# A change to a kernel

A Trainium2 kernel in raw Bass for eight cores. Each change is traced through the code before it is run; then its result is given, and at the end why.

## The inputs

From the reference program:

~~~python
D_MODEL = 1024
BATCH = 8
SEQ = 2048
DEPTH = 4
DEC_BATCH = 128
DEC_SEQ = 1
PAST_LEN = 16384
PAGE_SIZE = 128
N_META = 16
D_CONV = D_MODEL
CONV_A_WIDTH = 3
CONV_A_GROUPS = 16
D_RNN = D_MODEL
RG_HEADS = 16
RG_HEAD_DIM = D_RNN // RG_HEADS
CONV_B_WIDTH = 4
RG_C = 8.0
D_FF = 2816
FFN_CONV_WIDTH = 3
EPS = 1e-6
D_IN = 3 * D_CONV + 2 * D_RNN + 2 * D_MODEL
kernel_name = "hybrid_shortconv_rglru_convffn_meta_step"
def setup_inputs(seed: int = 0) -> dict:
    key = jax.random.key(seed)
    ks = jax.random.split(key, 40)
    f32 = jnp.float32
    nrm = lambda k, shape, s: jax.random.normal(k, shape, f32) * s
    u = jax.random.uniform(ks[30], (DEPTH, D_RNN), f32, 0.9, 0.999)
    s = u ** (1.0 / RG_C)
    rg_lambda = jnp.log(s) - jnp.log1p(-s)
    return {
        "x_prompt": nrm(ks[0], (BATCH, SEQ, D_MODEL), 1.0),
        "x_sample": nrm(ks[1], (DEC_BATCH, DEC_SEQ, D_MODEL), 1.0),
        "state_conv_a": nrm(ks[2], (DEPTH, DEC_BATCH, CONV_A_WIDTH - 1, D_CONV), 1.0),
        "state_conv_b": nrm(ks[3], (DEPTH, DEC_BATCH, CONV_B_WIDTH - 1, D_RNN), 1.0),
        "state_rglru": nrm(ks[4], (DEPTH, DEC_BATCH, D_RNN), 0.5),
        "state_conv_ffn": nrm(ks[5], (DEPTH, DEC_BATCH, FFN_CONV_WIDTH - 1, D_FF), 1.0),
        "meta_tokens": nrm(ks[6], (N_META, D_MODEL), 1.0),
        "norm_mix": 1.0 + nrm(ks[7], (DEPTH, D_MODEL), 0.02),
        "norm_ffn": 1.0 + nrm(ks[8], (DEPTH, D_MODEL), 0.02),
        "norm_final": 1.0 + nrm(ks[9], (D_MODEL,), 0.02),
        "w_in": nrm(ks[10], (DEPTH, D_MODEL, D_IN), D_MODEL ** -0.5),
        "b_gate": nrm(ks[11], (DEPTH, 2 * D_MODEL), 0.02),
        "conv_a_w": nrm(ks[12], (DEPTH, CONV_A_WIDTH, D_CONV), CONV_A_WIDTH ** -0.5),
        "w_a_out": nrm(ks[13], (DEPTH, D_CONV, D_MODEL), D_CONV ** -0.5),
        "conv_b_w": nrm(ks[14], (DEPTH, CONV_B_WIDTH, D_RNN), CONV_B_WIDTH ** -0.5),
        "conv_b_b": nrm(ks[15], (DEPTH, D_RNN), 0.02),
        "rg_w_a": nrm(ks[16], (DEPTH, RG_HEADS, RG_HEAD_DIM, RG_HEAD_DIM), RG_HEAD_DIM ** -0.5),
        "rg_b_a": nrm(ks[17], (DEPTH, D_RNN), 0.02),
        "rg_w_x": nrm(ks[18], (DEPTH, RG_HEADS, RG_HEAD_DIM, RG_HEAD_DIM), RG_HEAD_DIM ** -0.5),
        "rg_b_x": nrm(ks[19], (DEPTH, D_RNN), 0.02),
        "rg_lambda": rg_lambda,
        "w_b_out": nrm(ks[20], (DEPTH, D_RNN, D_MODEL), D_RNN ** -0.5),
        "w_o": nrm(ks[21], (DEPTH, D_MODEL, D_MODEL), D_MODEL ** -0.5),
        "ffn_w_up": nrm(ks[22], (DEPTH, D_MODEL, D_FF), D_MODEL ** -0.5),
        "ffn_w_gate": nrm(ks[23], (DEPTH, D_MODEL, D_FF), D_MODEL ** -0.5),
        "ffn_conv_w": nrm(ks[24], (DEPTH, FFN_CONV_WIDTH, D_FF), FFN_CONV_WIDTH ** -0.5),
        "ffn_conv_b": nrm(ks[25], (DEPTH, D_FF), 0.02),
        "ffn_w_down": nrm(ks[26], (DEPTH, D_FF, D_MODEL), D_FF ** -0.5),
    }
~~~

## The kernel

This version passes the check below. Parts that the changes do not touch are left out, as marked.

~~~python
from contextlib import ExitStack
import numpy as np
import concourse.bass as bass
import concourse.mybir as mybir
from concourse.bass_utils import run_bass_kernel_spmd
F32 = mybir.dt.float32
BF16 = mybir.dt.bfloat16
AF = mybir.ActivationFunctionType
ALU = mybir.AluOpType
L = 4
D = 1024
DC = 8
DFF = 2816
FC = 22
DIN = 7168
NMETA = 16
SEQ = 2048
NS = 16
NTOK = NMETA + SEQ + NS
NG = 3
NU = L * NG
GT = 704
TILE = (352, 352, 336)
NPR = (704, 704, 656)
EPS = 1e-6
NV = 208
V_G1, V_G2, V_BG, V_CAW, V_CBW, V_CBB, V_RBA, V_RBX, V_LAM, V_FCW, V_FCB = (
    0, 8, 16, 32, 56, 88, 96, 104, 112, 120, 186)
def build_nc():
    nc = bass.Bass("TRN2", target_bir_lowering=False)
    def din(name, shape):
        return nc.dram_tensor(name, list(shape), F32, kind="ExternalInput").ap()
    def dout(name, shape):
        return nc.dram_tensor(name, list(shape), F32, kind="ExternalOutput").ap()
# ... lines 35 to 55 left out
    with ExitStack() as st:
        def sbt(name, shape, dt):
            return st.enter_context(nc.sbuf_tensor(name, list(shape), dt))
        def sem(name):
            return st.enter_context(nc.semaphore(name))
# ... lines 61 to 93 left out
        wm = sbt("wm", [128, 4 * 4096], BF16)
# ... lines 95 to 118 left out
        psa = st.enter_context(nc.psum_tensor("psa", [128, 8, 512], F32))
        UNITS = [(l, g) for l in range(L) for g in range(NG)]
        def nt_of(u):
            return TILE[u % NG]
        def wide(u):
            return 2 * TILE[u % NG]
        def bank(b, u):
            return psa[:, b, 0:nt_of(u)]
        def pair(p, u):
            return psa[:, 2 * p:2 * p + 2, 0:nt_of(u)]
        def two(ap):
            return ap.rearrange("p (t n) -> p t n", t=2)
        def xcols(u, c, t=None):
            g0 = (u % NG) * GT
            if t is None:
                return x_sb[:, c, g0:g0 + wide(u)]
            return x_sb[:, c, g0 + t * nt_of(u):g0 + (t + 1) * nt_of(u)]
        def tcols(u, t):
            return slice(t * nt_of(u), (t + 1) * nt_of(u))
# ... lines 138 to 143 left out
        d_R = [sem(f"d_R{j}") for j in range(4)]
        d_h = [sem("d_h0"), sem("d_h1")]
        d_sta, d_stb, d_sth, d_stf = (sem(n) for n in ("d_sta", "d_stb", "d_sth", "d_stf"))
        o_y, o_oa, o_ob, o_oh, o_of = (sem(n) for n in ("o_y", "o_oa", "o_ob", "o_oh", "o_of"))
        o_sha, o_shb, o_shf = (sem(n) for n in ("o_sha", "o_shb", "o_shf"))
        m_st, m_s2, m_g, m_x, m_C, m_h, m_B, m_r, m_i = (
            sem(n) for n in ("m_st", "m_s2", "m_g", "m_x", "m_C", "m_h", "m_B", "m_r", "m_i"))
        m_ma, m_mb, m_ya, m_yb, m_o, m_u, m_gt, m_dn = (
            sem(n) for n in ("m_ma", "m_mb", "m_ya", "m_yb", "m_o", "m_u", "m_gt", "m_dn"))
        a_pro, a_sq1, a_sq2, a_ln, a_rstd = (sem(n) for n in ("a_pro", "a_sq1", "a_sq2", "a_ln", "a_rstd"))
        a_G, a_xr, a_C, a_cb, a_ca, a_xcb, a_t, a_A, a_ti, a_M = (
            sem(n) for n in ("a_G", "a_xr", "a_C", "a_cb", "a_ca", "a_xcb", "a_t", "a_A", "a_ti", "a_M"))
        a_ga, a_gb, a_u, a_cf, a_si = (sem(n) for n in ("a_ga", "a_gb", "a_u", "a_cf", "a_si"))
        v_pro, v_c0, v_hn, v_ua, v_cb, v_ca, v_ya, v_M, v_B1, v_B2, v_H, v_yb = (
            sem(n) for n in ("v_pro", "v_c0", "v_hn", "v_ua", "v_cb", "v_ca", "v_ya", "v_M", "v_B1", "v_B2",
                             "v_H", "v_yb"))
        v_pa, v_pb, v_mix, v_xo, v_cf, v_zz, v_x6, v_ys, v_sum = (
            sem(n) for n in ("v_pa", "v_pb", "v_mix", "v_xo", "v_cf", "v_zz", "v_x6", "v_ys", "v_sum"))
        p_hb, p_ha, p_hf, p_sb, p_sa, p_sf, p_m1, p_y, p_ys, p_sh, p_hs, p_hist, p_ca, p_M, p_q = (
            sem(n) for n in ("p_hb", "p_ha", "p_hf", "p_sb", "p_sa", "p_sf", "p_m1", "p_y", "p_ys", "p_sh", "p_hs", "p_hist", "p_ca", "p_M", "p_q"))
        VPRO = 17
# ... lines 165 to 176 left out
        def whole_rank(u, kind):
            extra = sum(1 for w in range(NU - 1) if UNITS[w][0] == L - 1 and (w + 1 < u if kind == 1 else w < u))
            return (u if kind == 1 else u + 2) + extra
        def sq1_count(u, kind, j):
            return 4 * whole_rank(u, kind) + j + 1
        def sum_count(u, kind, j):
            return 9 * (whole_rank(u, kind) - 1) + (2 * j + 1 if j < 4 else 9)
        def last_taken(u, kind):
            return st_rank[(u, kind, 0)]
        def hn1_count(u):
            return 24 * u + 16
        def hn2_count(u, t):
            return 24 * u + 24 + 8 * t
        def steps(u, c, rows, per, extra=1):
            return per * (rows * u + c) + extra * (rows * (u // NG) + (c if u % NG == NG - 1 else 0))
        HIST = 13
        def hs_count(i):
            u, c = divmod(i, DC)
            return (u // NG) * 3 * DC + (3 * (c + 1) if u % NG == NG - 1 else 0)
        def squares2_rows(n):
            return [zz[:, FC - 2, 0:n], zz[:, FC - 1, 0:n], fine[:, 2, :].bitcast(BF16)[:, 0:n]]
        def squares2(u, o, t):
            return yab[:, (8 + o) * (GT // 2):(8 + o) * (GT // 2) + nt_of(u)]
        SEQ = (0, 1, 2, 3, 0, 1, 2, 3, 0, 1, 2, 3, 1, 2, 0, 1, 2, 0, 1, 2, 3)
        RP = [wm[:, 4096 * j:4096 * (j + 1)] for j in range(4)]
        SP = [wm[:, 8192 * j:8192 * j + 5120] for j in range(2)]
        HALF = [wm[:, 8192 * j + 5120:8192 * j + 5120 + FC * 128] for j in range(2)]
        def ring_value(u, k):
            return 16 * (SEQ.count(SEQ[k]) * u + SEQ[:k + 1].count(SEQ[k]))
        def w1_value(u, c):
            return 16 * (4 * u + c // 2 + 1)
        def last_down(o):
            value = 16 * (o // 4 + 1)
            j = (o % 4) // 2
            if o % 2 == 0:
                return HALF[j], d_h[j], 16 * 4 * (NU - 1) + value
            return SP[j][:, 0:FC * 128], d_S[j], 16 * 4 * NU + value
        with nc.Block() as block:
            @block.tensor
            def _(pe):
                def group(out, lhs, rhs, first=True, last=True):
                    ins = None
                    for k in range(len(lhs)):
                        ins = pe.matmul(out, lhs[k], rhs[k], start=(first and k == 0),
                                        stop=(last and k == len(lhs) - 1))
                    return ins
                def stats(b, u, t, sq):
                    group(bank(b, u), [ones_bf[:]] * DC, [sq[:, c, tcols(u, t)] for c in range(DC)]).then_inc(m_st, 1)
                def stats_of_halves(b, u, kind, t):
                    if t == 0:
                        pe.wait_ge(v_sum, sum_count(u, kind, 4))
                    group(bank(b, u), [ones_bf[:]] * 2, [halves[:, h, tcols(u, t)] for h in range(2)]).then_inc(m_st, 1)
                def both(p, u, W, src):
                    for t in range(2):
                        ins = group(bank(2 * p + t, u), [W(k) for k in range(DC)],
                                    [src[:, k, tcols(u, t)] for k in range(DC)])
                    return ins
                def down(u, o, p, place):
                    W6 = place.rearrange("p (kc j) -> p kc j", kc=FC)
                    for t in range(2):
                        ins = group(bank(2 * p + t, u), [W6[:, kk, :] for kk in range(FC)],
                                    [zz[:, kk, tcols(u, t)] for kk in range(FC)])
                    ins.then_inc(m_dn, 1)
                def mixers_front(u, c, W1):
                    i = DC * u + c
                    if u == 0:
                        pe.wait_ge(d_piece[c % 2], 16 * ((c + 1) // 2))
                    else:
                        pe.wait_ge(d_S[c % 2], w1_value(u, c))
                    if c == 0:
                        pe.wait_ge(v_hn, hn1_count(u))
                        pe.wait_ge(a_u, FC * u)
                        pe.wait_ge(a_ln, norm_rank[(u, 1, 1)] + 1)
                    else:
                        pe.wait_ge(v_ua, i)
                    both(0, u, W1(3), hn1).then_inc(m_x, 1)
                    if c == 0:
                        pe.wait_ge(v_zz, FC * u - 1 if u else 0)
                    else:
                        pe.wait_ge(a_t, i)
                    both(1, u, W1(4), hn1).then_inc(m_g, 1)
                    if u > 0:
                        pe.wait_ge(d_h[c % 2], 16 * (4 * (u - 1) + c // 2 + 1))
                        if c == 0:
                            pe.wait_ge(v_zz, FC * u)
                        else:
                            pe.wait_ge(a_ti, i)
                        down(u - 1, c, 2, HALF[c % 2])
                    if u == 0:
                        pe.wait_ge(d_S[c % 2], w1_value(0, c))
                        pe.wait_ge(a_xr, i + 1)
                        both(0, u, W1(2), hn1).then_inc(m_h, 1)
                    if c == 0:
                        pe.wait_ge(v_zz, FC * u)
                    else:
                        pe.wait_ge(v_ya, i)
                    both(3, u, W1(1), hn1).then_inc(m_C, 1)
                def heads(b, gate, u, c, t, swapped):
                    for h in range(2):
                        rows = slice(64 * h, 64 * h + 64)
                        to = 64 * (1 - h if swapped else h)
                        ins = pe.matmul(psa[to:to + 64, b, 0:nt_of(u)], rgw[rows, gate, c, rows], xcb[rows, tcols(u, t)],
                                        start=True, stop=True, tile_position=(64 * h, to))
                    return ins
                def idle(times):
                    for j in range(times):
                        pe.matmul(psa[:, 3, 0:128], ones_bf[:], ones_bf[:], start=True, stop=True)
                def first_chunk(W1):
                    def one(b, s, t, from_norm=False):
                        for k in range(DC):
                            if from_norm:
                                pe.wait_ge(v_hn, DC * t + k + 1)
                            ins = pe.matmul(bank(b, 0), W1(s)(k), hn1[:, k, tcols(0, t)], start=(k == 0), stop=(k == DC - 1))
                        return ins
                    idle(14)
                    pe.wait_ge(d_w0[0], 16)
                    pe.wait_ge(a_ln, 1)
                    for k in range(DC):
                        pe.wait_ge(v_hn, k + 1)
                        pe.matmul(bank(0, 0), W1(3)(k), hn1[:, k, tcols(0, 0)], start=(k == 0), stop=(k == DC - 1))
                        if k < DC - 1:
                            idle(2)
                    pe.wait_ge(a_sq1, 4)
                    stats(1, 0, 1, sq1)
                    pe.wait_ge(d_w0[1], 16)
                    one(2, 4, 0)
                    pe.wait_ge(d_w0[2], 16)
                    one(6, 1, 0)
                    one(4, 2, 0)
                    pe.wait_ge(a_ln, 2)
                    one(1, 3, 1, from_norm=True).then_inc(m_x, 1)
                    one(3, 4, 1).then_inc(m_g, 1)
                    one(7, 1, 1).then_inc(m_C, 1)
                    one(5, 2, 1).then_inc(m_h, 1)
                    pe.wait_ge(d_S[0], 16)
                    pe.wait_ge(a_C, 1)
                    both(3, 0, W1(0), hn1).then_inc(m_B, 1)
                def stage1(u):
                    l, g = UNITS[u]
                    for c in range(DC):
                        i = DC * u + c
                        v = SP[c % 2].rearrange("p (kc s j) -> p kc s j", kc=DC, s=5)
                        def W1(s):
                            return lambda k: v[:, k, s, :]
                        if u == 0 and c == 0:
                            first_chunk(W1)
                        else:
                            mixers_front(u, c, W1)
                        if u > 0:
                            pe.wait_ge(a_xr, i + 1)
                            both(0, u, W1(2), hn1).then_inc(m_h, 1)
                        if c == 0 and g == 0:
                            pe.wait_ge(d_rgw, 16 * (l + 1))
                        pe.wait_ge(a_xcb, i + 1)
                        pe.wait_ge(a_G, i + 1)
                        if u == 0:
                            for t in range(2):
                                ins = group(bank(2 + t, u), [rgw[:, 0, c, :]], [xcb[:, tcols(u, t)]])
                            ins.then_inc(m_r, 1)
                            if c > 0:
                                pe.wait_ge(a_ti, i)
                            else:
                                pe.wait_ge(v_ua, 1)
                            for t in range(2):
                                ins = group(bank(4 + t, u), [rgw[:, 1, c, :]], [xcb[:, tcols(u, t)]])
                            ins.then_inc(m_i, 1)
                        else:
                            pe.wait_ge(v_x6, DC * (u - 1) + c + 1)
                            for t in range(2):
                                r = heads(2 + t, 0, u, c, t, False)
                                ins = heads(4 + t, 1, u, c, t, True)
                            r.then_inc(m_r, 1)
                            ins.then_inc(m_i, 1)
                        if i > 0:
                            pe.wait_ge(a_C, i + 1)
                            both(3, u, W1(0), hn1).then_inc(m_B, 1)
                def stage2(u):
                    last_norm = u > 0 and UNITS[u - 1][0] == L - 1
                    def W2(m, s):
                        v = RP[SEQ[m]].rearrange("p (kc s j) -> p kc s j", kc=DC, s=4)
                        return lambda k: v[:, k, s, :]
                    def front(m):
                        i = DC * u + m
                        p = 0 if m == 0 else 2
                        pe.wait_ge(d_R[SEQ[m]], ring_value(u, m))
                        if m == 0:
                            pe.wait_ge(v_ua, DC * u + DC)
                        elif m == 1:
                            pe.wait_ge(a_ti, DC * u + DC)
                        else:
                            pe.wait_ge(a_ga, i)
                        both(p, u, W2(m, 2), hn1).then_inc(m_ma, 1)
                        if m == 0:
                            pe.wait_ge(a_t, DC * u + DC)
                        elif m == 1:
                            pe.wait_ge(v_ya, DC * u + DC)
                        else:
                            pe.wait_ge(a_gb, i)
                        both(p + 1, u, W2(m, 3), hn1).then_inc(m_mb, 1)
                    def back(m):
                        i = DC * u + m
                        if m == 0:
                            pe.wait_ge(a_ga, i + 1)
                            pe.wait_ge(v_ya, DC * u + DC)
                        else:
                            pe.wait_ge(v_pa, i)
                        if m == 4 and last_norm:
                            pe.wait_ge(a_ln, norm_rank[(u - 1, 3, 1)] + 1)
                        both(0, u, W2(m, 0), ya).then_inc(m_ya, 1)
                        if m == 0:
                            pe.wait_ge(a_gb, i + 1)
                            pe.wait_ge(v_yb, DC * u + DC)
                        else:
                            pe.wait_ge(v_pb, i)
                        both(1, u, W2(m, 1), yb).then_inc(m_yb, 1)
                    front(0)
                    for m in range(DC):
                        if m + 1 < DC:
                            front(m + 1)
                        back(m)
                        if m == 3 and last_norm:
                            pe.wait_ge(v_pa, DC * u + 4)
                            for t in range(2):
                                stats_of_halves(t, u - 1, 3, t)
                def stage3(u):
                    W3 = [RP[SEQ[k]].rearrange("p (kc j) -> p kc j", kc=DC) for k in (8, 9)]
                    def out(b, o, t, k0, k1):
                        return group(bank(b, u), [W3[o // 4][:, k, (o % 4) * 128:(o % 4 + 1) * 128] for k in range(k0, k1)],
                                     [mixed[:, k, tcols(u, t)] for k in range(k0, k1)], first=k0 == 0, last=k1 == DC)
                    x0 = 16 * u
                    pe.wait_ge(d_R[SEQ[8]], ring_value(u, 8))
                    pe.wait_ge(a_ga, DC * u + DC)
                    pe.wait_ge(a_gb, DC * u + DC)
                    pe.wait_ge(v_mix, DC * u + DC - 1)
                    for o in range(4):
                        out(4 + o, o, 0, 0, DC - 1)
                    pe.wait_ge(v_mix, DC * u + DC)
                    for o in range(4):
                        out(4 + o, o, 0, DC - 1, DC).then_inc(m_o, 1)
                    pe.wait_ge(d_R[SEQ[9]], ring_value(u, 9))
                    for o in range(4, 8):
                        out(o - 4, o, 0, 0, DC).then_inc(m_o, 1)
                    for o in range(4):
                        pe.wait_ge(v_xo, x0 + o + 1)
                        out(4 + o, o, 1, 0, DC).then_inc(m_o, 1)
                        if o == 1:
                            pe.wait_ge(a_sq2, x0 + 8)
# ... lines 424 to 429 left out
                def stage5(u):
                    x0 = 16 * u
                    def W5(f, s):
                        k = 10 + f // 2
                        v = RP[SEQ[k]].rearrange("p (kc s j) -> p kc s j", kc=DC, s=2)
                        return lambda kk: v[:, kk, s, (f % 2) * 128:(f % 2 + 1) * 128]
                    def one(b, W, t, from_norm=False):
                        for k in range(DC):
                            if from_norm:
                                pe.wait_ge(v_hn, hn2_count(u, t) - DC + k + 1)
                            ins = pe.matmul(bank(b, u), W(k), hn2[:, k, tcols(u, t)], start=(k == 0), stop=(k == DC - 1))
                        return ins
# ... lines 442 to 464 left out
                    def up(f):
                        if f % 2 == 0:
                            pe.wait_ge(d_R[SEQ[10 + f // 2]], ring_value(u, 10 + f // 2))
                        pe.wait_ge(a_u, FC * u + f - 1)
                        both((2 * f) % 4, u, W5(f, 0), hn2).then_inc(m_u, 1)
                    def gate(f):
                        pe.wait_ge(v_zz, FC * u + f - 1)
                        both((2 * f + 1) % 4, u, W5(f, 1), hn2).then_inc(m_gt, 1)
                    up(2)
# ... lines 474 to 493 left out
                for o in range(DC):
# ... lines 495 to 498 left out
                    if o == 0:
                        pe.wait_ge(a_u, FC * u + FC)
                        pe.wait_ge(v_zz, FC * u + FC - 2)
                        for t in range(2):
                            group(bank(2 * p + t, u), [W6[:, kk, :] for kk in range(FC - 2)],
                                  [zz[:, kk, tcols(u, t)] for kk in range(FC - 2)], last=False)
                        pe.wait_ge(v_zz, FC * u + FC)
                        for t in range(2):
                            ins = group(bank(2 * p + t, u), [W6[:, kk, :] for kk in range(FC - 2, FC)],
                                        [zz[:, kk, tcols(u, t)] for kk in range(FC - 2, FC)], first=False)
                        ins.then_inc(m_dn, 1)
                    else:
                        if o >= 4:
                            pe.wait_ge(v_x6, DC * u + o - 3)
                        down(u, o, p, place)
                pe.wait_ge(v_x6, DC * u + 6)
                for t in range(2):
                    for c in range(DC):
# ... lines 517 to 521 left out
            def _(act):
                LNEXP, GELU, EXP, SQRT, SIGM, SILU = (
# ... lines 524 to 526 left out
                def square1(u, kind, j):
                    g0 = (u % NG) * GT
                    r = 2 * (j % 2)
                    if j >= 2:
                        act.wait_ge(v_sum, sum_count(u, kind, j - 2))
                    elif whole_rank(u, kind) > 1:
                        act.wait_ge(v_sum, 9 * (whole_rank(u, kind) - 2) + 2 * (j + 2) + 1)
                    act.activation(wide_sq[:, r:r + 2, 0:wide(u)], x_sb[:, 2 * j:2 * j + 2, g0:g0 + wide(u)],
                                   AF.Square).then_inc(a_sq1, 1)
                def rstd_of(b, u, kind, t):
                    rank = norm_rank[(u, kind, t)]
                    rows = (rstd2 if kind == 2 else rstd1)[:, tcols(u, t)]
                    if kind == 2:
                        act.wait_ge(m_s2, 2 * u + t + 1)
                    else:
                        act.wait_ge(m_st, st_rank[(u, kind, t)] + 1)
                    act.activation(rows, bank(b, u), AF.Ln, bias=epsv[:, 0:1]).then_inc(a_ln, 1)
                    act.wait_ge(a_ln, rank + 1)
                    act.activation(rows, rows, AF.Exp, scale=-0.5).then_inc(a_rstd, 1)
                def stage1(u):
                    l, g = UNITS[u]
                    n = NPR[g]
                    W = wide(u)
                    last = g == NG - 1
                    def copy_C(c):
                        i = DC * u + c
                        act.wait_ge(m_C, i + 1)
                        if i > 0:
                            act.wait_ge(v_ya, i)
                        act.copy(two(bC[:, 0:W]), pair(3, u)).then_inc(a_C, 1)
                    def root(c):
                        i = DC * u + c
                        if u == 0:
                            act.wait_ge(p_M, i + 1)
                        else:
                            act.wait_ge(v_M, i + 1 - DC)
                        act.activation(bM[:, 0:W], bM[:, 0:W], AF.Sqrt, bias=onev[:, 0:1], scale=-1.0).then_inc(a_M, 1)
                    for c in range(DC):
# ... lines 565 to 597 left out
                        A, B = (rowA[c % 2], rowB[c % 2]) if u == 0 else (bA, bB)
# ... lines 599 to 608 left out
                        if u == 0:
                            act.activation(two(B[:, 0:W]), pair(2, u), AF.Tanh, bias=hbx[:, l, c:c + 1],
                                           scale=0.5).then_inc(a_ti, 1)
                        else:
                            for h in range(2):
                                there = slice(64 * (1 - h), 64 * (1 - h) + 64)
                                here = slice(64 * h, 64 * h + 64)
                                ins = act.activation(two(bB[here, 0:W]), psa[there, 4:6, 0:nt_of(u)], AF.Tanh,
                                                     bias=hbx[here, l, c:c + 1], scale=0.5)
                            ins.then_inc(a_ti, 1)
                        table(EXP)
                        act.wait_ge(a_t, i + 1)
# ... lines 621 to 625 left out
                def stage2(u):
                    l, g = UNITS[u]
                    W = wide(u)
                    last_norm = u > 0 and UNITS[u - 1][0] == L - 1
                    for m in range(DC):
                        i = DC * u + m
                        q = m % 2
                        p = 0 if m == 0 else 2
                        act.wait_ge(m_ma, i + 1)
                        if m >= 2:
                            act.wait_ge(v_mix, i - 1)
                        elif m == 0:
                            act.wait_ge(v_ya, DC * u + DC)
                            act.wait_ge(v_B1, DC * u + DC)
                        else:
                            act.wait_ge(v_H, DC * u + DC)
                            act.wait_ge(p_hs, hs_count(DC * u + DC - 1))
                        act.activation(two(gA[q][:, 0:W]), pair(p, u), AF.Sigmoid,
                                       bias=vecs[:, l, V_BG + m:V_BG + m + 1]).then_inc(a_ga, 1)
                        act.wait_ge(m_mb, i + 1)
                        act.activation(two(gB[q][:, 0:W]), pair(p + 1, u), AF.Sigmoid,
                                       bias=vecs[:, l, V_BG + 8 + m:V_BG + 9 + m]).then_inc(a_gb, 1)
                        if last_norm and m in (1, 2):
                            if m == 1:
                                act.wait_ge(v_x6, DC * u)
                            square1(u - 1, 3, 2 * m - 2)
                            square1(u - 1, 3, 2 * m - 1)
                        if last_norm and m == 4:
                            act.wait_ge(p_sb, steps(u + 1, 0, DC, 1))
                            table(LNEXP)
                            for t in range(2):
                                rstd_of(t, u - 1, 3, t)
                            table(SIGM)
                        if 3 <= m < 7 and u + 1 < NU:
                            if m == 3 and u < 2:
                                act.wait_ge(d_x[u + 1], 64)
                            square1(u + 1, 1, m - 3)
                    table(LNEXP)
                def stage3(u):
                    def square2(t, o):
                        n = nt_of(u)
                        act.wait_ge(v_xo, 16 * u + 8 * t + o + 1)
                        if t == 1:
                            out = squares2(u, o, 1)
                        else:
                            if o >= 4:
                                act.wait_ge(p_q, 5 * u + (1, 2, 2, 4)[o - 4])
                            out = squares2_rows(n)[2] if o == DC - 1 else fine[:, (0, 1, 2, 3, 0, 2, 1)[o], 0:n]
                        act.activation(out, xcols(u, o, t), AF.Square).then_inc(a_sq2, 1)
# ... lines 675 to 689 left out
                def stage5(u):
                    l, g = UNITS[u]
                    n = NPR[g]
                    W = wide(u)
                    last = g == NG - 1
                    def gate(f):
                        act.wait_ge(v_cf, steps(u, f + 1, FC, 2))
                        act.activation(bV[f % 2][:, 0:W], bV[f % 2][:, 0:W], AF.Silu).then_inc(a_si, 1)
                    table(SILU)
                    for f in range(FC):
# ... lines 700 to 710 left out
                        if f >= 2:
                            act.wait_ge(v_zz, i - 1)
                        tf = vecs[:, l, V_FCW + 3 * f:V_FCW + 3 * f + 1]
                        fb = vecs[:, l, V_FCB + f:V_FCB + f + 1]
# ... lines 715 to 740 left out
                for o in range(DC):
                    act.wait_ge(v_x6, DC * u + o + 1)
                    act.activation(sq2[:, o, 0:wide(u)], xcols(u, o), AF.Square).then_inc(a_sq2, 1)
                for t in range(2):
# ... lines 745 to 750 left out
            def _(dve):
                def scale1(u, c):
                    l = UNITS[u][0]
                    if c == 0:
                        dve.wait_ge(a_rstd, norm_rank[(u, 1, 1)] + 1)
                    dve.scalar_tensor_tensor(hn1[:, c, 0:wide(u)], xcols(u, c), vecs[:, l, V_G1 + c:V_G1 + c + 1],
                                             rstd1[:, 0:wide(u)], ALU.mult, ALU.mult).then_inc(v_hn, 1)
                def scale2(u, t, c):
                    l = UNITS[u][0]
                    if c == 0:
                        dve.wait_ge(a_rstd, norm_rank[(u, 2, t)] + 1)
                    dve.scalar_tensor_tensor(hn2[:, c, tcols(u, t)], xcols(u, c, t), vecs[:, l, V_G2 + c:V_G2 + c + 1],
                                             rstd2[:, tcols(u, t)], ALU.mult, ALU.mult).then_inc(v_hn, 1)
                def scale3(u, c):
                    if c == 0:
                        dve.wait_ge(a_rstd, norm_rank[(u, 3, 1)] + 1)
                        dve.wait_ge(d_gf, 16)
                    dve.scalar_tensor_tensor(xcols(u, c), xcols(u, c), gfin[:, c:c + 1], rstd1[:, 0:wide(u)], ALU.mult,
                                             ALU.mult).then_inc(v_ys, 1)
                def sum_piece(u, kind, j):
                    W = wide(u)
# ... lines 772 to 780 left out
                    if j == 3:
# ... lines 782 to 785 left out
                        dve.tensor_tensor(halves[:, 1, 0:W], ssum[:, 0:W], halves[:, 0, 0:W], ALU.subtract).then_inc(v_sum, 1)
                def down_add(u, o, p):
                    dve.wait_ge(m_dn, DC * u + o + 1)
                    xo = two(xcols(u, o))
                    dve.tensor_tensor(xo, pair(p, u), xo, ALU.add).then_inc(v_x6, 1)
                def stage1(u):
                    l, g = UNITS[u]
                    n = NPR[g]
                    W = wide(u)
                    last = g == NG - 1
                    def product(c):
                        i = DC * u + c
                        dve.wait_ge(m_h, i + 1)
                        dve.wait_ge(a_C, i + 1)
                        if i > 0:
                            dve.wait_ge(p_sa, steps(u, c, DC, 1))
                            dve.wait_ge(v_ca, steps(u, c, DC, 2))
                        dve.tensor_tensor(two(bua[:, 2:2 + W]), two(bC[:, 0:W]), pair(0 if i > 0 else 2, u), ALU.mult).then_inc(v_ua, 1)
                    def gated(c):
                        i = DC * u + c
                        B = rowB[c % 2] if u == 0 else bB
                        dve.wait_ge(a_ti, i + 1)
                        dve.scalar_tensor_tensor(B[:, 0:W], B[:, 0:W], 1.0, bxc[:, 0:W], ALU.add,
                                                 ALU.mult).then_inc(v_B1, 1)
                    def decay(c):
                        i = DC * u + c
                        gated(c)
                        dve.wait_ge(a_A, i + 1)
                        dve.tensor_tensor(bM[:, 0:W], bA[:, 0:W], bA[:, 0:W], ALU.mult).then_inc(v_M, 1)
                    def recur(c):
                        i = DC * u + c
                        dve.wait_ge(a_M, i + 1)
                        if g == 0:
                            dve.wait_ge(p_m1, DC * l + c + 1)
                        A, B = (rowA[c % 2], rowB[c % 2]) if u == 0 else (bA, bB)
                        dve.wait_ge(v_B1, i + 1)
                        dve.scalar_tensor_tensor(B[:, 0:W], B[:, 0:W], 0.5, bM[:, 0:W], ALU.mult,
                                                 ALU.mult).then_inc(v_B2, 1)
                        dve.wait_ge(v_B2, i + 1)
                        if i > 0:
                            dve.wait_ge(p_sh, i)
                            dve.wait_ge(p_hs, hs_count(i - 1))
                            dve.wait_ge(v_yb, i)
                        if g == 0:
                            dve.tensor_tensor_scan(bH[:, 0:n], A[:, 0:n], B[:, 0:n], 0.0, ALU.mult,
                                                   ALU.add).then_inc(v_H, 1)
                        else:
                            dve.wait_ge(p_sh, DC * (u - 1) + c + 1)
                            dve.tensor_tensor_scan(bH[:, 0:n], bA[:, 0:n], bB[:, 0:n], car_h[:, c:c + 1],
                                                   ALU.mult, ALU.add).then_inc(v_H, 1)
                        dve.wait_ge(v_H, i + 1)
                        dve.wait_ge(a_G, i + 1)
                        if last:
                            dve.wait_ge(p_hs, hs_count(i) - 1)
                        if c == 0:
                            dve.wait_ge(p_sf, steps(u, 0, FC, 1))
                        dve.tensor_tensor(yb[:, c, 0:W], bG[c % 2][:, 0:W], bH[:, 0:W], ALU.mult).then_inc(v_yb, 1)
                    for c in range(DC):
                        i = DC * u + c
                        tb = [vecs[:, l, V_CBW + 4 * c + k:V_CBW + 4 * c + k + 1] for k in range(4)]
                        ta = [vecs[:, l, V_CAW + 3 * c + k:V_CAW + 3 * c + k + 1] for k in range(3)]
                        if u > 0 and c > 0:
                            decay(c - 1)
                        nb = steps(u, c, DC, 3)
                        dve.wait_ge(a_cb, steps(u, c + 1, DC, 1, 0))
                        if last:
                            if c == 0:
                                dve.wait_ge(p_hist, HIST * (l + 1))
                            dve.scalar_tensor_tensor(bxc[:, n:n + NS], bxr[:, n + 3:n + 3 + NS], tb[3],
                                                     sb_in[:, c, 0, :], ALU.mult, ALU.add).then_inc(v_cb, 1)
                            nb += 1
                        for k in range(1, 4):
                            if k > 1:
                                dve.wait_ge(v_cb, nb)
                            dve.scalar_tensor_tensor(bxc[:, 0:n], bxr[:, k:k + n], tb[k], bxc[:, 0:n], ALU.mult,
                                                     ALU.add).then_inc(v_cb, 1)
                            nb += 1
                        if c > 0:
                            recur(c - 1)
                        if u > 0:
                            down_add(u - 1, c, 2)
                        product(c)
                        if u == 0:
                            gated(c)
                        na = steps(u, c, DC, 2)
                        if u == 0:
                            dve.wait_ge(p_ca, i + 1)
                        else:
                            dve.wait_ge(a_ca, i + 1 - DC)
                        if last:
                            dve.scalar_tensor_tensor(bC[:, n:n + NS], bua[:, n + 2:n + 2 + NS], ta[2],
                                                     sa_in[:, c, 0, :], ALU.mult, ALU.add).then_inc(v_ca, 1)
                            na += 1
                        for k in range(1, 3):
                            if k > 1:
                                dve.wait_ge(v_ca, na)
                            dve.scalar_tensor_tensor(bC[:, 0:n], bua[:, k:k + n], ta[k], bC[:, 0:n], ALU.mult,
                                                     ALU.add).then_inc(v_ca, 1)
                            na += 1
                        dve.wait_ge(m_B, i + 1)
                        dve.wait_ge(v_ca, na)
                        dve.tensor_tensor(two(ya[:, c, 0:W]), pair(3, u), two(bC[:, 0:W]), ALU.mult).then_inc(v_ya, 1)
                    if u > 0:
                        decay(DC - 1)
                    recur(DC - 1)
                    if u == 0:
                        dve.wait_ge(d_vec, 32)
                def stage2(u):
                    W = wide(u)
                    last_norm = u > 0 and UNITS[u - 1][0] == L - 1
                    for m in range(DC):
                        i = DC * u + m
                        q = m % 2
                        dve.wait_ge(m_ya, i + 1)
                        dve.wait_ge(a_ga, i + 1)
                        dve.tensor_tensor(two(gA[q][:, 0:W]), two(gA[q][:, 0:W]), pair(0, u), ALU.mult).then_inc(v_pa, 1)
                        dve.wait_ge(m_yb, i + 1)
                        dve.wait_ge(a_gb, i + 1)
                        dve.tensor_tensor(two(gB[q][:, 0:W]), two(gB[q][:, 0:W]), pair(1, u), ALU.mult).then_inc(v_pb, 1)
                        dve.wait_ge(v_pb, i + 1)
                        dve.tensor_tensor(mixed[:, m, 0:W], gA[q][:, 0:W], gB[q][:, 0:W], ALU.add).then_inc(v_mix, 1)
                        if last_norm and m in (1, 2):
                            sum_piece(u - 1, 3, 2 * m - 2)
                            sum_piece(u - 1, 3, 2 * m - 1)
                        if 3 <= m < 7 and u + 1 < NU:
                            sum_piece(u + 1, 1, m - 3)
                        if last_norm and m >= 5:
                            for c in range(3 * (m - 5), min(3 * (m - 4), DC)):
                                scale3(u - 1, c)
                def stage3(u):
                    def add(t, o):
                        b = (4, 5, 6, 7, 0, 1, 2, 3)[o] if t == 0 else (4, 5, 6, 7, 1, 3, 5, 7)[o]
                        dve.wait_ge(m_o, 16 * u + 8 * t + o + 1)
                        xo = xcols(u, o, t)
                        dve.tensor_tensor(xo, bank(b, u), xo, ALU.add).then_inc(v_xo, 1)
                    for o in range(DC):
                        add(0, o)
                    for o in range(3):
                        add(1, o)
                    for o in range(3, DC):
                        scale2(u, 0, o - 3)
                        add(1, o)
                    for c in range(5, DC):
                        scale2(u, 0, c)
                    dve.wait_ge(v_xo, 16 * u + 16)
                    for c in range(DC):
                        scale2(u, 1, c)
                def stage5(u):
                    l, g = UNITS[u]
                    n = NPR[g]
                    W = wide(u)
                    last = g == NG - 1
                    def gate(f):
                        i = FC * u + f
                        dve.wait_ge(m_gt, i + 1)
                        dve.wait_ge(a_si, i + 1)
                        dve.tensor_tensor(two(zz[:, f, 0:W]), two(bV[f % 2][:, 0:W]), pair((2 * f + 1) % 4, u),
                                          ALU.mult).then_inc(v_zz, 1)
                    for f in range(FC):
                        q = f % 2
                        tf = [vecs[:, l, V_FCW + 3 * f + k:V_FCW + 3 * f + k + 1] for k in range(3)]
                        if f > 0:
# ... lines 948 to 985 left out
                    dve.wait_ge(v_pro, at + 1)
                    dve.tensor_scalar(tp, tp, coef, None, ALU.add).then_inc(v_pro, 1)
                    at += 2
                dve.wait_ge(v_pro, 14)
                dve.scalar_tensor_tensor(tmpv[1], tp, 2.0, tu, ALU.mult, ALU.mult)
                dve.tensor_scalar(tmpv[2], tmpv[0], 0.0, None, ALU.max).then_inc(v_pro, 1)
                dve.wait_ge(v_pro, 15)
                dve.tensor_tensor(tmpv[2], tmpv[2], tmpv[1], ALU.add).then_inc(v_pro, 1)
                dve.wait_ge(v_pro, 16)
                dve.tensor_scalar(sc05[:], tmpv[2], -4.0, None, ALU.mult).then_inc(v_pro, 1)
                dve.wait_ge(v_pro, VPRO)
                dve.wait_ge(d_vec, 16)
                for t in range(2):
                    dve.wait_ge(a_rstd, t + 1)
                    for c in range(DC):
                        dve.scalar_tensor_tensor(hn1[:, c, tcols(0, t)], xcols(0, c, t), vecs[:, 0, V_G1 + c:V_G1 + c + 1],
                                                 rstd1[:, tcols(0, t)], ALU.mult, ALU.mult).then_inc(v_hn, 1)
                for u in range(NU):
                    stage1(u)
                    stage2(u)
                    stage3(u)
                    stage5(u)
                u = NU - 1
                for o in range(DC):
                    down_add(u, o, o % 4)
                dve.wait_ge(v_x6, DC * NU)
                for c in range(DC - 2):
                    scale3(u, c)
            @block.gpsimd
            def _(pool):
                def load1(u, c):
                    s = c % 2
                    if c >= 2:
                        pool.wait_ge(m_B, DC * u + c - 1)
                    elif u > 0:
                        pool.wait_ge(m_gt, FC * u - (4 if c == 0 else 0))
                    pool.dma_start(out=SP[s], in_=W1r[UNITS[u][0], c]).then_inc(d_S[s], 16)
                def load1_first(c, piece):
                    place = SP[c % 2].rearrange("p (kc s j) -> p kc s j", kc=DC, s=5)
                    src = W1r[0, c].rearrange("p (kc s j) -> p kc s j", kc=DC, s=5)
                    if c >= 2:
                        pool.wait_ge(m_B, c - 1)
                    if piece == 0:
                        pool.dma_start(out=place[:, :, 3:5, :], in_=src[:, :, 3:5, :]).then_inc(d_piece[c % 2], 16)
                    else:
                        pool.dma_start(out=place[:, :, 0:3, :], in_=src[:, :, 0:3, :]).then_inc(d_S[c % 2], 16)
                def load6(u, o):
                    if o < 2:
                        pool.wait_ge(m_gt, FC * u + (FC - 4 if o == 0 else FC))
                    else:
                        pool.wait_ge(m_dn, DC * u + o - 1)
                    pool.dma_start(out=HALF[o % 2], in_=W6r[UNITS[u][0], o]).then_inc(d_h[o % 2], 16)
                def ring(u, k):
                    l = UNITS[u][0]
                    s = SEQ[k]
                    if k < 4:
                        pool.wait_ge(m_B, DC * u + (7 if k < 2 else 8))
                    else:
                        j = max(j for j in range(k) if SEQ[j] == s)
                        if j < 8:
                            pool.wait_ge(m_yb, DC * u + j + 1)
                        elif j < 10:
                            pool.wait_ge(m_o, 16 * u + (12 if j == 8 else 16))
                        else:
                            pool.wait_ge(m_gt, FC * u + 2 * (j - 9))
                    src = W2r[l, k] if k < 8 else W3r[l, k - 8] if k < 10 else W5r[l, k - 10]
                    pool.dma_start(out=RP[s], in_=src).then_inc(d_R[s], 16)
                def stage3(u):
                    n = nt_of(u)
                    r = [fine[:, j, 0:n] for j in range(4)]
                    sums = squares2_rows(n)
                    at = 5 * u
                    pool.wait_ge(a_sq2, 16 * u + 2)
                    pool.tensor_tensor(r[1], r[1], r[0], ALU.add).then_inc(p_q, 1)
                    pool.wait_ge(a_sq2, 16 * u + 3)
                    pool.wait_ge(p_q, at + 1)
                    pool.tensor_tensor(sums[0], r[1], r[2], ALU.add).then_inc(p_q, 1)
                    pool.wait_ge(a_sq2, 16 * u + 5)
                    pool.tensor_tensor(r[3], r[3], r[0], ALU.add).then_inc(p_q, 1)
                    pool.wait_ge(a_sq2, 16 * u + 6)
                    pool.wait_ge(p_q, at + 3)
                    pool.tensor_tensor(r[3], r[3], r[2], ALU.add).then_inc(p_q, 1)
                    pool.wait_ge(a_sq2, 16 * u + 7)
                    pool.wait_ge(p_q, at + 4)
                    pool.tensor_tensor(sums[1], r[3], r[1], ALU.add).then_inc(p_q, 1)
                def halo(u, buf, w, car, done):
                    if u % NG == 0:
                        pool.memset(buf[:, 0:w], 0.0).then_inc(done, 1)
                    else:
                        pool.tensor_copy(buf[:, 0:w], car).then_inc(done, 1)
                def stage1(u):
                    l, g = UNITS[u]
                    n = NPR[g]
                    last = g == NG - 1
                    def decay0(c):
                        pool.wait_ge(a_A, c + 1)
                        if c > 0:
                            pool.wait_ge(v_B2, c)
                        A = rowA[c % 2]
                        pool.tensor_tensor(bM[:, 0:wide(u)], A[:, 0:wide(u)], A[:, 0:wide(u)], ALU.mult).then_inc(p_M, 1)
                    def after_scan(c):
                        i = DC * u + c
                        if g == 0:
                            pool.wait_ge(a_M, i + 1)
                            pool.memset(bM[:, 0:1], 1.0).then_inc(p_m1, 1)
                        if last:
                            hs = bH[:, n:n + NS]
                            if c == 0:
                                pool.wait_ge(d_sth, 16 * (l + 1))
                                if l > 0:
                                    pool.wait_ge(o_oh, 16 * l)
                            pool.wait_ge(a_A, i + 1)
                            pool.wait_ge(v_yb, i)
                            pool.tensor_tensor(hs, bA[:, n:n + NS], sh_in[:, c, :], ALU.mult).then_inc(p_hs, 1)
                            pool.wait_ge(v_B2, i + 1)
# ... lines 1101 to 1107 left out
                    def halo_b(c):
                        i = DC * u + c
                        if i > 0:
                            pool.wait_ge(v_cb, steps(u, c, DC, 3))
                            pool.wait_ge(p_sb, steps(u, c, DC, 1))
                        if c == 0:
                            pool.wait_ge(v_hn, hn1_count(u))
                        halo(u, bxr, 3, car_b[:, c, :], p_hb)
# ... lines 1116 to 1162 left out
                    def weight(at, rows, width, k):
                        w = vecs[:, l, at:at + rows * width].rearrange("p (c k) -> p c k", k=width)
                        return w[:, :, k:k + 1].to_broadcast([128, rows, NS])
                    def mul(s, at, rows, width, k):
                        pool.tensor_tensor(s[:, :, k, :], s[:, :, k, :], weight(at, rows, width, k),
                                           ALU.mult).then_inc(p_hist, 1)
                    def add(s, more):
                        pool.tensor_tensor(s[:, :, 0, :], s[:, :, 0, :], more, ALU.add).then_inc(p_hist, 1)
# ... lines 1171 to 1247 left out
                for o in range(2, DC):
# ... lines 1249 to 1251 left out
                    else:
                        pool.wait_ge(m_dn, DC * u + o - 3)
                    pool.dma_start(out=place, in_=W6r[L - 1, o]).then_inc(on, 16)
                pool.wait_ge(d_gf, 16)
                pool.wait_ge(v_x6, DC * NU)
                pool.wait_ge(a_sq2, 16 * NU + DC)
                for c in range(DC - 2, DC):
# ... lines 1259 to 1264 left out
            def _(sp):
# ... lines 1266 to 1273 left out
                for l in range(L):
# ... lines 1275 to 1283 left out
                    else:
# ... lines 1285 to 1288 left out
                        for j in range(4):
                            sp.wait_ge(v_zz, 3 * j + 2)
                            sp.dma_start(out=x_sb[:, 2 * j:2 * j + 2, 2 * GT:NTOK],
                                         in_=xT_v[:, 2 * j:2 * j + 2, 2 * GT:NTOK]).then_inc(d_x[2], 16)
# ... lines 1293 to 1323 left out
_NC_CACHE = {}
def _fm(v, nch):
    v = np.asarray(v)
    lead = v.shape[:-1]
    r = v.reshape(lead + (nch, 128))
    nd = r.ndim
    perm = (nd - 1, nd - 2) + tuple(range(nd - 2))
    return np.ascontiguousarray(r.transpose(perm))
def kernel(x_prompt, x_sample, state_conv_a, state_conv_b, state_rglru, state_conv_ffn,
# ... lines 1333 to 1400 left out
    R = res.results
# ... lines 1402 to 1411 left out
    def tm(a):
        Lh, P, nch, r = a.shape
        return a.transpose(0, 3, 2, 1).reshape(Lh, r, nch * P)
# ... lines 1415 to 1439 left out
~~~

## The check

Each version is built for the chip and then run in the instruction-level simulator with its race detector on. The run must end, and the outputs must be finite and agree with the reference within bounds. A version can fail by a data race, a semaphore race, a deadlock, NaN or inf, wrong values, a read of memory that it has not written, or a refusal by the build. The simulator fills memory that was never written with NaN and refuses most reads of bytes that still belong to an earlier tile.

## Change 1, to the kernel above

~~~diff
--- before.py
+++ after.py
@@ -255,13 +255,6 @@
                     else:
                         pe.wait_ge(a_t, i)
                     both(1, u, W1(4), hn1).then_inc(m_g, 1)
-                    if u > 0:
-                        pe.wait_ge(d_h[c % 2], 16 * (4 * (u - 1) + c // 2 + 1))
-                        if c == 0:
-                            pe.wait_ge(v_zz, FC * u)
-                        else:
-                            pe.wait_ge(a_ti, i)
-                        down(u - 1, c, 2, HALF[c % 2])
                     if u == 0:
                         pe.wait_ge(d_S[c % 2], w1_value(0, c))
                         pe.wait_ge(a_xr, i + 1)
@@ -341,7 +334,8 @@
                                 ins = group(bank(4 + t, u), [rgw[:, 1, c, :]], [xcb[:, tcols(u, t)]])
                             ins.then_inc(m_i, 1)
                         else:
-                            pe.wait_ge(v_x6, DC * (u - 1) + c + 1)
+                            if c > 0:
+                                pe.wait_ge(v_x6, DC * (u - 1) + c)
                             for t in range(2):
                                 r = heads(2 + t, 0, u, c, t, False)
                                 ins = heads(4 + t, 1, u, c, t, True)
@@ -350,6 +344,10 @@
                         if i > 0:
                             pe.wait_ge(a_C, i + 1)
                             both(3, u, W1(0), hn1).then_inc(m_B, 1)
+                        if u > 0:
+                            pe.wait_ge(d_h[c % 2], 16 * (4 * (u - 1) + c // 2 + 1))
+                            pe.wait_ge(a_ti, i + 1)
+                            down(u - 1, c, 2, HALF[c % 2])
                 def stage2(u):
                     last_norm = u > 0 and UNITS[u - 1][0] == L - 1
                     def W2(m, s):
@@ -363,6 +361,7 @@
                             pe.wait_ge(v_ua, DC * u + DC)
                         elif m == 1:
                             pe.wait_ge(a_ti, DC * u + DC)
+                            pe.wait_ge(v_x6, DC * u)
                         else:
                             pe.wait_ge(a_ga, i)
                         both(p, u, W2(m, 2), hn1).then_inc(m_ma, 1)
@@ -846,6 +845,7 @@
                         ta = [vecs[:, l, V_CAW + 3 * c + k:V_CAW + 3 * c + k + 1] for k in range(3)]
                         if u > 0 and c > 0:
                             decay(c - 1)
+                            down_add(u - 1, c - 1, 2)
                         nb = steps(u, c, DC, 3)
                         dve.wait_ge(a_cb, steps(u, c + 1, DC, 1, 0))
                         if last:
@@ -862,8 +862,6 @@
                             nb += 1
                         if c > 0:
                             recur(c - 1)
-                        if u > 0:
-                            down_add(u - 1, c, 2)
                         product(c)
                         if u == 0:
                             gated(c)
@@ -887,6 +885,7 @@
                         dve.tensor_tensor(two(ya[:, c, 0:W]), pair(3, u), two(bC[:, 0:W]), ALU.mult).then_inc(v_ya, 1)
                     if u > 0:
                         decay(DC - 1)
+                        down_add(u - 1, DC - 1, 2)
                     recur(DC - 1)
                     if u == 0:
                         dve.wait_ge(d_vec, 32)
~~~

### Trace

1. The hunks, in the diff's order.
 - `mixers_front` (tensor queue): the block `down(u - 1, c, 2, HALF[c % 2])` goes, with its waits on `d_h`, `v_zz` (c = 0) and `a_ti` at i (c > 0). Banks 4 and 5, `zz`, `HALF`, `m_dn`.
 - `stage1` heads: the wait `v_x6 >= DC*(u-1)+c+1` becomes `DC*(u-1)+c`, for c > 0 only.
 - End of a chunk: `down` is placed after `both(3, u, W1(0), hn1).then_inc(m_B, 1)`, with waits on `d_h` and `a_ti >= i + 1`.
 - `stage2` `front(1)`: adds `pe.wait_ge(v_x6, DC * u)`.
 - Vector `stage1`: `down_add(u-1, c-1, 2)` follows `decay(c-1)`; the call after `recur(c-1)` goes; `down_add(u-1, DC-1, 2)` follows `decay(DC-1)`.

2. Is `zz` complete at the moved product? The removed `v_zz >= FC*u` at c = 0 covered it. The remaining `if c == 0: pe.wait_ge(v_zz, FC * u)` before `both(3, u, W1(1), hn1)` stands earlier on the same queue, so it also covers the moved call. For u = 1, c = 0 that is `v_zz >= 22`, all 22 rows. Later chunks follow it. Closed.

3. Banks 4 and 5 at u = 1, c = 0. Stage 5 last wrote pair 2 with up(21), since (2*21)%4 = 2, and its evacuation raises `a_u`. The kept waits `a_u >= 22` and `v_zz >= 22` precede the heads, the same two conditions under which the old `down` wrote pair 2. The heads then write 4 and 5, the tanh reads them, and the new `a_ti >= i + 1 = 9` holds `down` until both tanh halves are done, since the increment sits on the second half. `down_add` reads after `m_dn >= 1` and raises `v_x6` to 1.
 At c = 1 the heads wait `v_x6 >= 1`, which is that add. At c = 7 they wait `v_x6 >= 7`. At u = 2, c = 4 they wait 12, which is the add of chunk 3 of unit 1. The removed `a_ti >= i` is implied, because `down(c-1)` waited on it. Closed.

4. After chunk 7, `front(0)` uses pairs 0 and 1 and `front(1)` uses pairs 2 and 3. The new `v_x6 >= DC*u` with u = 1 is 8, the add of chunk 7. For u = 0 it is 0 and passes. No bank conflict here.

5. Can tensor and vector wait on each other? The vector queue in iteration c runs `decay(c-1)`, which needs `a_ti` and `a_A` of c-1, and then waits for `m_dn` of c-1. The tensor queue reaches `down(c-1)` after B(c-1), which needs `a_C` of c-1, and after the tanh of c-1. None of that needs a vector instruction placed after `down_add(c-1)`: the convolution that feeds `a_xcb` of c-1 is one iteration earlier. At c = 7 the add after `decay(DC-1)` has the same shape. The scalar body is partly left out, but for u > 0 the printed `root(c)` waits only on `v_M`, which `decay` raises before the add. No cycle in the printed lines.

6. Weights of the moved product. `HALF` is refilled by `load6(u, o)`, which for o >= 2 waits `m_dn >= DC*u + o - 1`, meaning `down(o-2)` is complete. The tensor wait `16*(4*(u-1) + c//2 + 1)` is unchanged. For c = 6, u = 1 that is 64 on `d_h[0]`, the fourth load. The refill by `load6` itself is sound.

7. `HALF` has another writer, though. Columns of `wm`: `RP[1]` is 4096 to 8192, `RP[3]` is 12288 to 16384; `SP[0]` is 0 to 5120; `HALF[0]` is 8192*0+5120 = 5120 to 5120+22*128 = 7936; `HALF[1]` is 13312 to 16128. So `HALF[0]` lies inside `RP[1]` and `HALF[1]` inside `RP[3]`. Who releases the rings? In `ring(u, k)`, `if k < 4: pool.wait_ge(m_B, DC * u + (7 if k < 2 else 8))`. SEQ starts 0, 1, 2, 3, so k = 1 fills `RP[1]` and k = 3 fills `RP[3]`.

8. Numbers for u = 1. `ring(1, 1)` waits `m_B >= 15`, that is B of chunk 6. Before the change, `down(0, 6)` reading `HALF[0]` stood earlier on the tensor queue than that B. The Trainium skill's TensorE page says matmuls start and complete in program order, so `m_B` = 15 then covered the read. After the change `down(0, 6)` is issued after that B, and additionally waits for `a_ti >= 15`. `m_B` = 15 therefore says nothing about it: the DMA `out=RP[s]` may write 4096 to 8192 while 2 * 22 matmuls read 5120 to 7936.
 Likewise `ring(1, 3)` waits `m_B >= 16`, B of chunk 7, while `down(0, 7)` reads 13312 to 16128 of `HALF[1]` after that B.

9. Does anything else order the ring after the read? The order of the pool's calls is left out. The last `load6` of the unit, o = 7, waits `m_dn >= DC*(u-1)+6`, which is `down(5)`, short of chunks 6 and 7. No printed ring wait names `m_dn` or `v_x6`. An indirect order could come if the ring calls followed pool work that waits on vector results of chunk 7's later part, such as a `v_H` of `recur(7)`, since `down_add(7)` now precedes it. That cannot be read off. The separate thresholds 7 and 8 show the rings are meant to be released by `m_B` alone, with k < 2 released while chunk 7 is still running. Nor does the tensor side wait the other way: `d_R` is waited on only in `front`, after the read. The DMA page's advice to wait on a semaphore orders only what that semaphore covers, and here it does not cover the `down` issued after that B.

10. Remaining places. Readers of `x_sb` after the add: `square1(u-1, 3, ...)` in scalar `stage2` waits `v_x6 >= DC*u` at m = 1, still the full count. `square1(u+1, 1, ...)` reads another column group, as (u+1)%3 differs from (u-1)%3. The tail's `down` loop over `last_down` is untouched. All operands are the old ones, merely moved.

11. Weighing. Bank reuse, `zz` and the semaphore counts hold. The uncovered pair is the ring DMA into `RP[1]` and `RP[3]` against the moved product's reads of `HALF[0]` and `HALF[1]` in units 1 to 11, with `m_B` as its only printed release. Overwritten weights could also give wrong values, but the detector meets the unordered access first. The forecast is a data race in SBUF, first at u = 1, chunk 6; the hidden pool order is the only doubt.

Verdict before the run: it fails with a data race (chance of passing: 7 in 100).

### Result

The version failed with a data race.

~~~text
RaceCondition: Single-core race (core 0)
WRITE(wm) without proper synchronization with prior op WRITE(wm) that updates d_h0 to 64, but this WRITE only waited on d_h0 >= 48. Both are SDMA packets (numbered per (queue, engine) ring, over the whole run, in the order their producers registered them): prior is packets on SWDGE queue 0 (qPoolDynamic) engines 0,1,2,3,4,5,6,7,8,9,10,11,12,13,14,15 (#53 on engine 0); current is packets on SWDGE queue 0 (qPoolDynamic) engines 0,1,2,3,4,5,6,7,8,9,10,11,12,13,14,15 (#57 on engine 0): same ring (engine 0), but no packet from #53 up to (not including) #57 carries DMB or WB, and a bit on the later  [cut]
Prior Instruction I-46871 :  PL DMACopy out=[dt.bfloat16@wm_set+5120:[[16384, 128], [1, 2816]]] in=[dt.float32@W6r_set+2162688:[[2816, 128], [1, 2816]]] queue=qPoolDynamic mode=Copy oob_is_err=True cce_op=AluOpType.bypass single_packet=False ant_dge_precooked=False  update:S[d_h0]+=16
Current Instruction I-46907 :  PL DMACopy out=[dt.bfloat16@wm_set+4096:[[16384, 128], [1, 4096]]] in=[dt.float32@W2r_set+524288:[[4096, 128], [1, 4096]]] queue=qPoolDynamic mode=Copy oob_is_err=True cce_op=AluOpType.bypass single_packet=False ant_dge_precooked=False  update:S[d_R1]+=16
~~~

## Trying a fix

Step 8 found this for u = 1: "#53" is the chunk 6 load of `HALF[0]` (column 5120, `d_h0` 64), "#57" is `ring(1, 1)` (column 4096, `d_R1`). `m_B` no longer covers `down`, whose wait ordered both. The message is cut; `RP[3]` shares the fault.

~~~diff
--- before.py
+++ after.py
@@ -1040,4 +1040,6 @@
                     if k < 4:
                         pool.wait_ge(m_B, DC * u + (7 if k < 2 else 8))
+                        if u > 0 and k % 2 == 1:
+                            pool.wait_ge(m_dn, DC * (u - 1) + (7 if k == 1 else 8))
                     else:
                         j = max(j for j in range(k) if SEQ[j] == s)
~~~

`m_dn` 7 and 8 at u = 1 follow the products of chunks 6 and 7, which waited for `d_h` 64, so old reads and writes precede the rings. The products need only tensor order, `d_h` and `a_ti`. A deadlock would need pool work behind a ring that feeds `d_h` or `a_ti`; the left-out pool order is the main doubt. A lost indirect order in a unit with g = 2 could also show now. Chance of passing: 80 in 100.

The patched version passed the check.

The run confirms that `m_dn` at 7 and 8 restores the order, and that neither the feared deadlock nor a further lost order shows; the patched version was not run on a chip. The patch cures the fault and keeps the moved products. It gives up the start of two ring loads, and of Pool work queued behind them, before the down products of chunks 6 and 7 complete. The forecast's doubts rested on left-out lines. The printed message names only the `RP[1]` pair; that `RP[3]` shares the fault is read from the code, and the one run with both waits does not show it separately.

## Why change 1 failed

The rule comes from the code's own layout: `HALF[0]` and `HALF[1]` lie inside `RP[1]` and `RP[3]`. The first load of `RP[1]` or `RP[3]` in a unit must therefore follow the previous unit's last down product that reads that half, and with it the `load6` write that the product waited for. Before the change both products stood ahead of the B whose `m_B` count released the ring.

On a chip the ring write may also overtake the product's weight reads. The DMA page says a shared queue does not order writes. Harm is possible; not run.

The trace in hindsight. The forecast was right. Step 8 decided it, while steps 7 and 9 supplied the overlap and the lack of another printed wait. One clause of step 9 is false as written: `d_R` is not waited on only in `front`, since `stage3` and `up` wait on it too. Those waits also come after the reads, so the step's conclusion stands.

The trace described ring write against matmul reads; the message names ring write against the earlier `load6` write, which loses its order through the same moved product. Step 9's doubt about hidden pool order is settled for the reported pair: that order did not protect it. Its inference that the rings are "meant to be released by `m_B` alone" was a guess from the thresholds. Step 5's no-cycle finding rested partly on left-out scalar lines; the patched version, which keeps the move, shows no deadlock there.

To carry over. When a product is moved behind an instruction whose semaphore releases a buffer, recheck every loader of overlapping columns, under every alias, that waits on that semaphore. Check both the product's reads and the earlier DMA write whose completion the product had waited for.
